# A change to a kernel

A Trainium2 kernel in raw Bass. Each change is traced through the code before it is run; then its result is given, and at the end why.

## The inputs

From the reference program:

~~~python
D_MODEL = 1024
BATCH = 1
SEQ = 128
DEPTH = 2
DEC_BATCH = 1
DEC_SEQ = 256
PAST_LEN = 128
GRID_W = 64
EPS = 1e-6
N_MOD = 6
POOL_GROUPS = 4
POOL_WINDOWS = (2, 4, 8, 16)
POOL_DIM = D_MODEL // 2
POOL_GROUP_DIM = POOL_DIM // POOL_GROUPS
ATT_HEADS = 4
ATT_QK_DIM = 64
ATT_V_DIM = 2 * ATT_QK_DIM
ATT_QK_TOTAL = ATT_HEADS * 2 * ATT_QK_DIM
ATT_DIM = ATT_HEADS * ATT_V_DIM
ROPE_BASE = 10000.0
Q_BLOCK = 128
SSD_DIM = D_MODEL // 2
SSD_HEAD_DIM = 64
SSD_HEADS = SSD_DIM // SSD_HEAD_DIM
SSD_GROUPS = 2
SSD_STATE = 128
SSD_CONV_W = 3
SSD_CHUNK = 128
SSD_XBC_DIM = SSD_DIM + 2 * SSD_GROUPS * SSD_STATE
MIX_DIM = POOL_DIM + ATT_DIM + SSD_DIM
IN_SIZES = (POOL_DIM, ATT_QK_TOTAL, ATT_QK_TOTAL, ATT_DIM, SSD_DIM, SSD_XBC_DIM, 2 * SSD_HEADS)
IN_DIM = sum(IN_SIZES)
FFN_DIM = ((8 * D_MODEL // 3 + 127) // 128) * 128
FFN_CONV_W = 3
kernel_name = 'hybrid_flow_prefix_trunk'
~~~

The reference program's inputs, by name, type and shape:

~~~text
x_prompt: float32 [1, 128, 1024]
x_sample: float32 [1, 256, 1024]
c: float32 [1, 1024]
cache_attn_k: float32 [1, 2, 128, 4, 2, 64]
cache_attn_v: float32 [1, 2, 128, 4, 128]
state_ssd: float32 [1, 2, 2, 8, 64, 128]
c_ctx: float32 [1024]
w_mod: float32 [2, 1024, 6144]
b_mod: float32 [2, 6144]
norm1_g: float32 [2, 1024]
w_in: float32 [2, 1024, 3600]
pool_w: float32 [2, 4, 128, 128]
pool_scale: float32 [2, 512]
att_lambda: float32 [2, 4, 64]
att_subln_g: float32 [2, 128]
ssd_conv_w: float32 [2, 3, 1024]
ssd_conv_b: float32 [2, 1024]
ssd_dt_bias: float32 [2, 2, 8]
ssd_A_log: float32 [2, 2, 8]
ssd_D: float32 [2, 8]
ssd_norm_g: float32 [2, 512]
w_gate: float32 [2, 1024, 3072]
b_gate: float32 [2, 3072]
w_branch: float32 [2, 1536, 1024]
w_out: float32 [2, 1024, 1024]
norm2_g: float32 [2, 1024]
ffn_w_up: float32 [2, 1024, 5632]
ffn_conv_w: float32 [2, 3, 5632]
ffn_conv_b: float32 [2, 5632]
ffn_w_down: float32 [2, 2816, 1024]
final_norm_g: float32 [1024]
~~~

## The kernel

This version passes the check below. Parts that the changes do not touch are left out, as marked.

~~~python
from contextlib import ExitStack
import numpy as np
import concourse.bass as bass
from concourse import mybir
F32 = mybir.dt.float32
F32R = mybir.dt.float32r
ALU = mybir.AluOpType
ACT = mybir.ActivationFunctionType
AX = mybir.AxisListType
P = 128
D = 1024
KT = D // P
DEPTH = 2
SEQ, LAT, PAST = 128, 256, 128
GRID_W = 64
EPS = 1e-6
# ... lines 17 to 22 stand in the diff
QK = 64
SCALE = QK ** -0.5
SSD_H, SSD_P, SSD_G = 8, 64, 2
# ... lines 26 to 30 left out
FT = FFN // P
NEG = -1e30
TINY = 1e-37
XBC, UU, QQ, KK, VV, ZZ, GATE, BRANCH, OUT, UP, DOWN = (
    "xbc", "u", "q", "k", "v", "z", "gate", "branch", "out", "up", "down")
GROUPS = ([(XBC, j) for j in range(8)] + [(UU, j) for j in range(4)] + [(QQ, j) for j in range(4)]
          + [(KK, j) for j in range(4)] + [(VV, c) for c in range(NCH)] + [(ZZ, j) for j in range(4)]
          + [(GATE, j) for j in range(24)] + [(BRANCH, j) for j in range(24)]
          + [(OUT, j) for j in range(8)] + [(UP, j) for j in range(2 * FT)] + [(DOWN, j) for j in range(8)])
NG = len(GROUPS)
G_OF = {g: i for i, g in enumerate(GROUPS)}
BANKS = 4
# ... lines 43 to 45 left out
UNITS = ([(XBC, j, 0) for j in range(8)] + [(UU, j, 0) for j in range(4)] + [(QQ, j, 0) for j in range(4)]
# ... lines 47 to 49 left out
         + [(DOWN, j, c) for j in range(8) for c in range(3)])
NU = len(UNITS)
U_OF = {u: i for i, u in enumerate(UNITS)}
# ... lines 53 to 55 left out
POOLED_SQ = KT - 2
MODT = 6 * KT
MOD_HEAD = 2 * KT
MOD_G2 = 5 * KT
UP0 = U_OF[(UP, 0, 0)]
# ... lines 61 to 68 left out
for _u in range(DEPTH * NU):
# ... lines 70 to 78 left out
def joint_place(u):
    return next((u - u0 for u0 in (0, UP0) if u0 <= u < u0 + JOINT), None)
def updates(u):
    kind, _j, part = UNITS[u]
    return kind == OUT or kind == DOWN and part == 2
def closing_unit(g):
    kind, j = GROUPS[g]
    return U_OF[{VV: (VV, 0, 3), BRANCH: (BRANCH, j - j % 2, 0), DOWN: (DOWN, j, 2)}.get(kind, (kind, j, 0))]
def lo_number(n):
    return LO_NUMBER[n]
def done_after(u):
    kind, j, part = UNITS[u]
# ... lines 91 to 94 left out
    if kind == DOWN:
        return [G_OF[(DOWN, j)]] if part == 2 else []
    return [G_OF[(kind, j)]]
def mod_places():
    tiles = [(l, m) for l in range(DEPTH) for m in range(MODT)][MOD_HEAD:]
# ... lines 100 to 106 stand in the diff
MOD_PLACES = mod_places()
G2_LAST = [max(u for (_l, u), t in MOD_PLACES.items() if t == (lw, MODT - 1)) for lw in range(DEPTH)]
def mod_after(l, u):
    return MOD_PLACES.get((l, u))
MODS = [(l, u) for l in range(DEPTH) for u in range(NU) if mod_after(l, u)]
MOD_NO = {lu: i for i, lu in enumerate(MODS)}
MOD_LEAD = 4
def stream_order():
    order = []
    for n in range(DEPTH * NU + MOD_LEAD):
        if n < DEPTH * NU:
# ... lines 118 to 125 left out
for _u, (_k, _j, _c) in enumerate(UNITS):
    COLS[_u] = P * (DOWN_CUTS[_c][1] - DOWN_CUTS[_c][0]) if _k == DOWN else P * KT
# ... lines 128 to 135 left out
NBIAS = DEPTH * (MODT + KT)
TAB = {}
_at = 0
for _name, _n in (("ident", P), ("eps", 1), ("sel", 16), ("ones", P), ("le", P), ("ge", P), ("gt", P), ("lt", P),
# ... lines 140 to 146 left out
NMISC = 15
NCONV = 8 + 2 * FT
M_DT, M_DTT, M_SM, M_PW, M_ATT, M_SSD, M_N2 = 1, 2, 3, 4, 8, 12, 14
S_TASKS = ((0, 0), (1, 1), (2, 0), (2, 1))
ROTATE_SLOTS = (0, 1, 2, 3, 5, 6)
SLOT_PW, SLOT_X, SLOT_A, SLOT_S, SLOT_Y = 4, 14, 15, 17, 19
SLOT_BD = {4: (0, 1), 7: (2, 3)}
SLOT_WDC = 7
# ... lines 155 to 160 stand in the diff
    return y_ if rest == 0 and 0 <= y_ < NY else None
def norm_number(l, nth):
    return 2 * l + nth - 1
def count(l, per, i):
    return l * per + i + 1
class Steps:
    def __init__(self, eng, sem):
        self.eng, self.sem, self.n = eng, sem, 0
    def then(self, ins):
        ins.then_inc(self.sem, 1)
        self.n += 1
        self.eng.wait_ge(self.sem, self.n)
def tables():
# ... lines 174 to 179 left out
    put("ones", 1.0)
# ... lines 181 to 213 left out
def build(nc, wstream, whead, par, bias, tab, xs, xp, cvec, cvec_rows, kc, vc, st0, fng, y, newk, newv, news):
    ctx = ExitStack()
    with ctx:
        def sb(name, shape, dt=F32, where=ctx):
            return where.enter_context(nc.sbuf_tensor(name, shape, dt))
        def sem(name):
            return ctx.enter_context(nc.semaphore(name))
# ... lines 221 to 227 left out
        with ExitStack() as a:
            gates = sb("gates", [P, 24, T], where=a)
# ... lines 230 to 237 left out
        with ExitStack() as a:
            ah = sb("ah", [P, FT, T], F32R, where=a)
            al = sb("al", [P, FT, T], F32R, where=a)
        with ExitStack() as a:
            junk_front = sb("junk_front", [P, 2, D], where=a)
        with ExitStack() as a:
# ... lines 244 to 246 left out
        with ExitStack() as a:
            head = sb("head", [P, MOD_HEAD, P * KT], where=a)
        sb("main_region", [P, 24 * T + 8 * T + 4 * T + 4 * UW + HEADS * T])
        with ExitStack() as a:
# ... lines 251 to 255 left out
        with ExitStack() as a:
# ... lines 257 to 260 left out
            with ExitStack() as b:
# ... lines 262 to 264 left out
        with ExitStack() as a:
            junk_ffn = sb("junk_ffn", [P, 2, D], where=a)
            sq0 = sb("sq0", [P, KT, T], where=a)
# ... lines 268 to 273 stand in the diff
        sb("mixer_region", [P, 2 * KT * T + 2 * D])
        with ExitStack() as a:
            ada = sb("ada", [P, NCH, 2, 32], where=a)
# ... lines 277 to 279 left out
        th = sb("th", [P, 2, T])
        with ExitStack() as a:
            bd = sb("bd", [P, 4, P], F32R, where=a)
        sqa = sb("sqa", [P, T])
        rs = sb("rs", [P, T])
# ... lines 285 to 287 left out
        mod = sb("mod", [P, MODT, 2])
        macc = sb("macc", [P, MODT, 2])
# ... lines 290 to 308 left out
        with ExitStack() as a:
# ... lines 310 to 314 left out
        fg = sb("fg", [P, KT])
# ... lines 316 to 320 left out
        misc = ctx.enter_context(nc.psum_tensor("misc", [P, 512], F32))
        mix5 = ctx.enter_context(nc.psum_tensor("mix5", [P, 512], F32))
        mix6 = ctx.enter_context(nc.psum_tensor("mix6", [P, 512], F32))
        mix7 = ctx.enter_context(nc.psum_tensor("mix7", [P, 512], F32))
        dtc = gates[:, 13, :]
        end_state = [b[:, :, :].rearrange("p a t -> p (a t)")[:, 0:4 * P] for b in (th, cv)]
        shift_bank = (mix7, mix5, mix7, mix5)
        mz = misc[:, 0:T]
        ring = [cv[:, 0, :], cv[:, 1, :], th[:, 0, :], th[:, 1, :]]
        def prm_(name, i=0, n=1):
            at = PAR[name][0] + i
            return prm[:, at:at + n]
        wdt = prm_("wdt", 0, KT * 16).rearrange("p (k c) -> p k c", k=KT)
        def tab_(name):
            at, n = TAB[name]
            return tb[:, at:at + n]
        ident, ones, le, ge, gt, lt = (tab_(n) for n in ("ident", "ones", "le", "ge", "gt", "lt"))
# ... lines 338 to 350 left out
        fg_in = sem("fg_in")
# ... lines 352 to 361 left out
        mod_used = sem("mod_used")
# ... lines 363 to 369 left out
        misc_done = sem("misc_done")
        att_ss = sem("att_ss")
        z_ss = sem("z_ss")
        zeroed = sem("zeroed")
        sq_done = sem("sq_done")
        sq_sum = sem("sq_sum")
# ... lines 376 to 381 stand in the diff
        x_new = sem("x_new")
        cv_init = sem("cv_init")
        cv_done = sem("cv_done")
# ... lines 385 to 436 left out
        gb_done = sem("gb_done")
        mg_done = sem("mg_done")
# ... lines 439 to 445 stand in the diff
        pool_step = sem("pool_step")
        SP_N1, SP_OP, SP_OT, SP_Z, SP_MG, SP_N2, SP_FF = 0, 8, 12, 16, 20, 28, 36
        NSPLIT = SP_FF + FT
        F_N1, F_MG, F_N2, F_FF = 0, 8, 16, 24
        NFULL = F_FF + FT
# ... lines 451 to 459 left out
        def group_read(eng, l, g):
            kind, j = GROUPS[g]
            s_, per, i = {XBC: (cv_done, NCONV, j), UP: (cv_done, NCONV, 8 + j), UU: (u_in, 4, j), QQ: (qk_in, 8, j),
                          KK: (qk_in, 8, HEADS + j), VV: (v_in, NCH, j), ZZ: (z_done, 4, j), GATE: (g_done, 24, j),
                          BRANCH: (gb_done, 24, j), OUT: (x_new, 16, j), DOWN: (x_new, 16, KT + j)}[kind]
            eng.wait_ge(s_, count(l, per, i))
        def misc_read(eng, l, i):
            if i == 0 or i == M_N2:
                eng.wait_ge(rs_ready, count(l, 2, i == M_N2))
            elif i == M_DT:
                eng.wait_ge(dt_in, l + 1)
            elif i == M_DTT:
                eng.wait_ge(dt_raw, l + 1)
            elif i == M_SM:
                eng.wait_ge(sm_done, l + 1)
            elif i < M_ATT:
                eng.wait_ge(op_done, count(l, 4, i - M_PW))
            elif i < M_SSD:
# ... lines 478 to 482 left out
        def _(sp):
            sp.dma_start(cs[:, :], cvec).then_inc(cs_in, 16)
            sp.dma_start(bm[:, :], bias).then_inc(cs_in, 16)
            sp.dma_start(tb[:, 0:TAB_FIRST], tab[:, 0:TAB_FIRST]).then_inc(ones_in, 16)
            def load_head(j):
                sp.dma_start(head[:, 2 * j:2 * j + 2, :], whead[j].rearrange("p (a c) -> p a c", a=2)) \
                    .then_inc(head_in[j], 16)
            load_head(0)
            sp.dma_start(x[:, :, 0:LAT], xs).then_inc(x_in, 16)
            sp.dma_start(x[:, :, CTX0:T], xp).then_inc(x_in, 16)
            for j in range(1, KT // 2):
                load_head(j)
            for i, (l, kind, u) in enumerate(STREAM):
                if i == JOINT:
                    for j in range(KT // 2, KT):
                        load_head(j)
                    sp.dma_start(tb[:, TAB_FIRST:NTAB], tab[:, TAB_FIRST:NTAB]).then_inc(tab_in, 16)
                if kind == "w":
                    if l or u >= NRAW:
                        wait_lo(sp, l * NU + u - NRAW)
                    sp.dma_start(raw[:, raw_slot(u), 0:COLS[u]], wstream[i, :, 0:COLS[u]]) \
                        .then_inc(raw_in[raw_slot(u)], 16)
                else:
                    n = MOD_NO[l, u]
# ... lines 507 to 512 stand in the diff
            nc.gpsimd.memset(cv[:, :, :], 0.0).then_inc(zeroed, 1)
            nc.gpsimd.memset(cpad[:, :, :], 0.0).then_inc(zeroed, 1)
            def sum_square(j, n):
                if j >= POOLED_SQ:
                    return
                pool.wait_ge(sq_done, KT + (KT - 1) * n + j + 1)
                if j == 0:
                    nc.gpsimd.tensor_copy(sqa[:, :], th[:, 0, :]).then_inc(sq_sum, 1)
                else:
                    pool.wait_ge(sq_sum, POOLED_SQ * n + j)
                    nc.gpsimd.tensor_tensor(sqa[:, :], sqa[:, :], th[:, j % 2, :], ALU.add).then_inc(sq_sum, 1)
# ... lines 524 to 541 left out
            def pooling(l, j):
                tmp = [gates[:, 20:22, :].rearrange("p a t -> p (a t)")[:, 0:UW],
# ... lines 544 to 557 left out
                for (a, b), u0 in zip(SEGS, (ULAT, UCTX)):
# ... lines 559 to 563 left out
                    ins = nc.gpsimd.tensor_tensor(out[:, a:b], out[:, a:b], ut[:, j, u0:u0 + n], ALU.subtract)
# ... lines 565 to 570 left out
            pool.dma_start(fg[:, :], fng).then_inc(fg_in, 16)
            for l in range(DEPTH):
                if l:
                    pool.wait_ge(mod_used, sum(lu[0] < l for lu in MODS))
# ... lines 575 to 577 left out
                for u in range(NU):
                    if u == OUT0:
                        pool.wait_ge(mod_used, sum(lu < (l, UP0) for lu in MODS))
# ... lines 581 to 604 left out
                    if BRANCH0 + 5 <= u < BRANCH0 + 9:
                        for j in (2 * (u - BRANCH0 - 5), 2 * (u - BRANCH0 - 5) + 1):
                            pool.wait_ge(gb_done, count(l, 24, KT + j))
                            nc.gpsimd.tensor_tensor(gates[:, j, :], gates[:, j, :], gates[:, KT + j, :], ALU.add) \
# ... lines 609 to 613 left out
                    if OUT0 <= u < UP0:
                        if u == OUT0:
                            pool.wait_ge(misc_done, count(l, NMISC, 0))
                        sum_square(u - OUT0, norm_number(l, 1))
                    if u == DOWN0 + 2 and l + 1 < DEPTH:
                        pool.wait_ge(h_full, count(l, NFULL, NFULL - 1))
                        load_params(l + 1)
                    if u >= DOWN0 and UNITS[u][2] == 2:
# ... lines 622 to 631 stand in the diff
        @block.tensor
        def _(pe):
            mm = nc.tensor.matmul
            def mean_squares(l, i):
# ... lines 636 to 646 stand in the diff
                        last = mm(acc[2 * v + k // 4][:, P * (k % 4):P * (k % 4) + P],
                                  cpad[:, k, v:v + 1].to_broadcast([P, P]), ident, start=True, stop=True)
                    last.then_inc(rows_made, 1)
            def shift_pair(p):
# ... lines 651 to 654 left out
                for k in range(KT):
                    g = k % 4
                    last = mm(mix6[32 * g:32 * g + 32, 0:2 * P], cpad[:, k, :], head[:, 4 * p:4 * p + 3:2, P * k:P * k + P],
                              start=(k < 4), stop=(k >= 4))
                last.then_inc(part_done, 1)
            def shift_sums(p):
# ... lines 661 to 663 left out
                for i in range(2):
                    last = mm(shift_bank[p][:, 2 * i:2 * i + 2], part[:, P * i:P * i + P], tab_("sel")[:, 0:2],
                              start=True, stop=True)
                last.then_inc(head_done, 1)
            def first_squares():
                for j in range(KT):
                    pe.wait_ge(sq_done, j + 1)
                    last = mm(mz, ones, sq0[:, j, :], start=(j == 0), stop=(j == KT - 1))
                last.then_inc(misc_done, 1)
            def misc_turn(l, i):
                if i:
                    misc_read(pe, l, i - 1)
                elif l:
# ... lines 677 to 681 left out
            def unit(l, u):
# ... lines 683 to 691 left out
                if kind == VV:
                    for c in range(NCH):
                        g = G_OF[(VV, c)]
                        bank = acc[g % BANKS] if part else open_bank(g)
# ... lines 696 to 701 left out
                elif kind == BRANCH:
                    b = j // KT
                    src = ((hh, hl, 0), (hh, hl, 4), (osh, osl, 0))[b]
                    for jj in range(2):
                        g = G_OF[(BRANCH, j + jj)]
                        bank = open_bank(g)
# ... lines 708 to 715 left out
                elif kind == DOWN:
                    g = G_OF[(DOWN, j)]
                    k0, k1 = DOWN_CUTS[part]
                    bank = open_bank(g) if part == 0 else acc[g % BANKS]
# ... lines 720 to 724 left out
                else:
                    g = G_OF[(kind, j)]
                    bank = open_bank(g)
# ... lines 728 to 735 left out
            def joint(l, u0, split0):
# ... lines 737 to 771 left out
                mm(banks[0][:, 0:T], w1, hl[:, KT - 1, :], start=False, stop=True).then_inc(unit_used, 1)
# ... lines 773 to 775 left out
            def time_steps(l):
# ... lines 777 to 784 left out
                last.then_inc(misc_done, 1)
            def time_transposes(l):
# ... lines 787 to 790 left out
                last.then_inc(misc_done, 1)
            def cumulative(l):
# ... lines 793 to 803 left out
                last.then_inc(misc_done, 1)
# ... lines 805 to 899 left out
            def mixers(l, s):
# ... lines 901 to 912 left out
                if SLOT_PW <= s < SLOT_PW + 4:
# ... lines 914 to 916 left out
                    mm(mz, prm_("plw", P * j, P), gates[:, 16 + j, :], start=True, stop=True).then_inc(misc_done, 1)
# ... lines 918 to 921 left out
                if SLOT_A <= s < SLOT_A + HEADS:
# ... lines 923 to 925 left out
                    mm(mz, ones, rst[:, h, :], start=True, stop=True).then_inc(misc_done, 1)
# ... lines 927 to 932 left out
                if SLOT_RMS <= s < SLOT_RMS + 2:
# ... lines 934 to 937 left out
                    mm(mz, ones, rst[:, 2 * g + 1, :], start=False, stop=True).then_inc(misc_done, 1)
# ... lines 939 to 946 left out
            for l in range(DEPTH):
                if l:
                    mean_squares(l, 0)
                for u in range(NU):
                    if u in (0, UP0):
                        if u:
                            mean_squares(l, M_N2)
                        joint(l, u, SP_N2 if u else SP_N1)
                    elif u not in (1, 2, UP0 + 1, UP0 + 2):
# ... lines 956 to 958 left out
            mean_squares(DEPTH, 0)
        @block.scalar
        def _(act):
            af = nc.scalar.activation
            step = Steps(act, act_step)
            eps = tab_("eps")
            def hi(l, u):
                act.wait_ge(raw_in[raw_slot(u)], raw_value(l, u))
                if l * NU + u >= NHL:
                    act.wait_ge(unit_used, l * NU + u - NHL + 1)
# ... lines 969 to 981 stand in the diff
                af(dst, src, ACT.Copy).then_inc(h_hi, 1)
            def ahead(l, u):
                n = l * NU + u + AHEAD
                if n < DEPTH * NU:
                    hi(n // NU, n % NU)
            def affine(b, scale, shift0, j):
                for v, (a0, a1) in enumerate(SEGS):
                    last = af(b[:, a0:a1], b[:, a0:a1], ACT.Identity, bias=mod[:, shift0 + j, v:v + 1],
                              scale=scale[:, j, v:v + 1])
                step.then(last)
            def first_norm():
                for j in range(KT):
                    b = cv[:, j % 2, :]
                    act.wait_ge(h_full, F_N1 + j + 1)
# ... lines 996 to 1000 left out
            def prescale(l, nth):
                scale = sc2 if nth else sc1
                act.wait_ge(scale_ready, KT // 2 + 2 * l + nth)
                if nth:
# ... lines 1005 to 1007 left out
                for j in range(2):
                    for v, (a0, a1) in enumerate(SEGS):
                        last = af(ring[j][:, a0:a1], x[:, j, a0:a1], ACT.Identity, scale=scale[:, j, v:v + 1])
                    last.then_inc(prescaled, 1)
            def norm(l, nth):
# ... lines 1013 to 1021 stand in the diff
                        affine(b, scale, shift0, j)
                        high(l, None, hh[:, j, :], b)
                act.preload_act_table_set(TANH_EXP)
            def shift_part(p):
# ... lines 1026 to 1028 left out
                af(part[:, :], mix6[:, 0:2 * P], ACT.Copy).then_inc(part_in, 1)
            def params(l):
# ... lines 1031 to 1033 left out
                af(eal[:, :], prm_("alog", 0, 16), ACT.Exp)
                af(wd[:, :, 0:16], wdt, ACT.Copy).then_inc(wd_hi, 1)
                act.wait_ge(lam_sum, l + 1)
                af(lams[:, 2:4], lams[:, 0:2], ACT.Exp).then_inc(lam_exp, 1)
            def row_tanh(n, rows, junk):
                act.wait_ge(crow_in, 16 * n)
                for v in range(2):
                    af(junk[:, v, :], rows[:, v, :], ACT.Tanh, scale=0.5).then_inc(crow_tanh, 1)
            def square(n, j):
                act.wait_ge(x_new, KT * n + j + 1)
                if j >= 2:
                    act.wait_ge(sq_sum, POOLED_SQ * n + j - 1)
                af(th[:, j % 2, :], x[:, j, :], ACT.Square).then_inc(sq_done, 1)
            def evac(l, g):
                kind, j = GROUPS[g]
                bank = acc[g % BANKS]
# ... lines 1050 to 1063 left out
                elif kind == UU:
                    act.wait_ge(pads, l + 1)
                    af(ut[:, j, ULAT:ULAT + LAT], bank[:, 0:LAT], ACT.Copy)
                    af(ut[:, j, UCTX:UCTX + SEQ], bank[:, CTX0:T], ACT.Copy).then_inc(u_in, 1)
                elif kind in (QQ, KK):
                    dst = qt[:, j, :] if kind == QQ else kt_[:, j, PAST:PAST + T]
                    af(dst, bank[:, 0:T], ACT.Copy).then_inc(qk_in, 1)
                elif kind == VV:
                    af(vv[:, 1 + j, :], bank[:, :], ACT.Copy).then_inc(v_in, 1)
                elif kind == ZZ:
# ... lines 1074 to 1077 left out
                    af(th[:, j % 2, :], bank[:, 0:T], ACT.Tanh, scale=0.5).then_inc(z_tanh, 1)
                elif kind == GATE:
                    if j >= 16:
                        act.wait_ge(op_done, count(l, 4, 3))
                    if j >= LATE_TILE:
                        act.wait_ge(mod_used, MOD_NO[l, LATE[-1]] + 1)
                    af(gates[:, j, :], bank[:, 0:T], ACT.Tanh, bias=bgh[:, j:j + 1], scale=0.5).then_inc(g_done, 1)
            def conv_silu(l, g):
                kind, j = GROUPS[g]
                n = j if kind == XBC else 8 + j
                if kind == XBC or kind == UP and j % 2 == 0:
                    act.wait_ge(cv_done, count(l, NCONV, n))
                    b_ = j % 2
                    if kind == UP and j:
                        act.wait_ge(h_full, count(l, NFULL, F_FF + j // 2 - 1))
                    af(th[:, b_, :], cv[:, b_, :], ACT.Tanh).then_inc(cv_tanh, 1)
            def probabilities(l, i):
# ... lines 1095 to 1099 left out
                for m_, bank in enumerate((mix5, mix6)):
                    last = af(pr[:, i % 2, m_, 0:nk], bank[:, 0:nk], ACT.Exp, bias=nmb[:, i % 2, m_:m_ + 1],
                              scale=SCALE, accum_out=rsm[:, i % 2, m_:m_ + 1])
                last.then_inc(exp_done, 1)
            def mixers(l, s):
                if 2 <= s < NATT + 2:
# ... lines 1106 to 1110 left out
                    af(ot[:, h, CHUNK0[t]:CHUNK0[t] + P], mix5[:, 3 * P:4 * P], ACT.Copy).then_inc(o_done, 1)
                if 1 <= s < NATT + 1:
# ... lines 1113 to 1117 left out
                    af(at_[:, i % 2, 0:n], mix7[:, 0:n], ACT.Copy).then_inc(at_done, 1)
                if s < NATT:
                    probabilities(l, s)
                if s == 0:
                    act.wait_ge(misc_done, count(l, NMISC, M_DT))
                    af(dtc[0:32, :], mz[0:32, :], ACT.Copy).then_inc(dt_in, 1)
                if s == 2:
                    act.wait_ge(dt_raw, l + 1)
                    step.then(af(dte[:, :], dte[:, :], ACT.Exp))
                    af(dte[:, :], dte[:, :], ACT.Ln, bias=1.0).then_inc(dt_log, 1)
                if s == 3:
                    act.wait_ge(sm_done, l + 1)
                    af(ede[:, :], sm[:, 48:144], ACT.Exp).then_inc(ede_done, 1)
# ... lines 1131 to 1137 left out
                if SLOT_X <= s < SLOT_X + NCH:
# ... lines 1139 to 1141 left out
                    af(bg[:, c, :], mix6[:, :], ACT.Copy).then_inc(xt_in, 1)
                if SLOT_A <= s < SLOT_A + HEADS:
                    h = s - SLOT_A
                    if h == HEADS - 1:
                        act.preload_act_table_set(LN_EXP)
                        act.wait_ge(dt_floor, l + 1)
                        af(dte[:, :], dte[:, :], ACT.Ln).then_inc(ln_done, 1)
                    act.wait_ge(misc_done, count(l, NMISC, M_ATT + h))
                    af(rst[:, h, :], mz, ACT.Copy).then_inc(att_ss, 1)
                    if h == HEADS - 1:
                        act.wait_ge(att_ss, count(l, HEADS, h))
                        step.then(af(rst[:, :, :], rst[:, :, :], ACT.Ln, bias=eps, scale=1.0 / P))
                        af(rst[:, :, :], rst[:, :, :], ACT.Exp, scale=-0.5).then_inc(ors_done, 1)
                if SLOT_S + 2 <= s < SLOT_S + 4:
# ... lines 1156 to 1159 left out
                    af(end_state[k - 2], mix7[:, :], ACT.Copy).then_inc(st_done, 1)
                if scan_task(s) is not None:
# ... lines 1162 to 1169 left out
                    af(ee[:, :, :], ee[:, :, :], ACT.Exp).then_inc(e_done, 1)
# ... lines 1171 to 1174 left out
                if SLOT_RMS <= s < SLOT_RMS + 2:
                    g = s - SLOT_RMS
                    act.wait_ge(misc_done, count(l, NMISC, M_SSD + g))
                    af(rst[:, 2 * g, :], mz, ACT.Copy).then_inc(z_ss, 1)
# ... lines 1179 to 1187 left out
            for v in range(2):
                act.wait_ge(rows_made, v + 1)
                af(crow[:, v, :], rows_ps[:, v, :], ACT.Copy, scale=2.0).then_inc(crow_ready, 1)
            act.wait_ge(x_in, 32)
            act.wait_ge(zeroed, 2)
            for j in range(KT):
                af(sq0[:, j, :], x[:, j, :], ACT.Square).then_inc(sq_done, 1)
            act.preload_act_table_set(LN_EXP)
            act.wait_ge(ones_in, 16)
            for l in range(DEPTH):
# ... lines 1198 to 1210 left out
                for u in range(NU):
                    if u == UP0:
                        inv_rms(l, M_N2, D)
# ... lines 1214 to 1216 left out
                    if u == PREP and l + 1 < DEPTH:
                        params(l + 1)
                    if UNITS[u] in ((OUT, 4, 0), (DOWN, 4, 2)):
# ... lines 1220 to 1230 left out
                    for g in done:
                        kind, j = GROUPS[g]
                        if kind in (XBC, UP):
                            conv_silu(l, g)
                            if kind == UP and j % 2:
                                high(l, F_FF + j // 2, ah[:, j // 2, :], cv[:, 1, :])
# ... lines 1237 to 1242 stand in the diff
                                prescale(l + 1, 0)
                        if kind == BRANCH and j >= 2 * KT:
                            high(l, F_MG + j - 2 * KT, mh[:, j - 2 * KT, :], cv[:, j % 2, :])
# ... lines 1246 to 1263 left out
            inv_rms(DEPTH, 0, D)
        @block.vector
        def _(dve):
            ts, tt, stt = nc.vector.tensor_scalar, nc.vector.tensor_tensor, nc.vector.scalar_tensor_tensor
            step = Steps(dve, dve_step)
            def lo(l, u):
# ... lines 1270 to 1273 left out
                tt(wl[:, s, 0:n], raw[:, raw_slot(u), 0:n], wh[:, s, 0:n].bitcast(F32), ALU.subtract).then_inc(lo_done, 1)
            def low(l, i, dst, src, high_):
                dve.wait_ge(h_hi, count(l, NSPLIT, i))
                tt(dst, src, high_.bitcast(F32), ALU.subtract).then_inc(h_lo, 1)
            def ahead(l, u):
                n = l * NU + u + AHEAD
                if n < DEPTH * NU:
                    lo(n // NU, n % NU)
            def norm(l, nth):
                split0, shift0 = (SP_N2, 3 * KT) if nth else (SP_N1, 0)
# ... lines 1284 to 1289 stand in the diff
                        dve.wait_ge(h_lo, count(l, NSPLIT, split0 + j - 4))
                    tt(ring[j % 4], x[:, j, :], rs[:, :], ALU.mult).then_inc(h_full, 1)
                def low_tile(j):
                    if j >= 2:
                        low(l, split0 + j, hl[:, j, :], ring[j % 4], hh[:, j, :])
                        return
                    dve.wait_ge(h_hi, count(l, NSPLIT, split0 + j))
                    for v, (a0, a1) in enumerate(SEGS):
# ... lines 1298 to 1304 stand in the diff
                    full(j)
                    low_tile(j - 2)
                low_tile(KT - 2)
                low_tile(KT - 1)
            def first_norm(p):
                for j in (2 * p, 2 * p + 1):
# ... lines 1311 to 1313 left out
                    else:
                        dve.wait_ge(rs_ready, 1)
                    tt(cv[:, j % 2, :], x[:, j, :], rs[:, :], ALU.mult).then_inc(h_full, 1)
            def rows_silu(n, rows, junk):
                for v in range(2):
                    dve.wait_ge(crow_tanh, 2 * n + v - 1)
                    stt(out=rows[:, v, :], in0=junk[:, v, :], scalar=1.0, in1=rows[:, v, :], op0=ALU.add,
                        op1=ALU.mult).then_inc(crow_ready, 1)
                dve.wait_ge(crow_ready, 2 * n + 2)
            def modulation(l, u):
# ... lines 1324 to 1327 left out
                junk, rows = (junk_front, crow) if u < MIX0 else (junk_late, crow_late) if u < UP0 else (junk_ffn, crow)
                dve.wait_ge(mod_in[n % NMOD], 16 * (n // NMOD + 1))
                for v in range(2):
                    last = stt(out=junk[:, v, :], in0=rawm[:, n % NMOD, :], scalar=1.0, in1=rows[:, v, :], op0=ALU.mult,
                               op1=ALU.mult, accum_out=macc[:, m, v:v + 1])
                last.then_inc(mod_used, 1)
                dve.wait_ge(mod_used, n + 1)
# ... lines 1335 to 1353 left out
            def scale_pair(p):
# ... lines 1355 to 1357 left out
                tt(mod[:, j0:j1, :], shift_bank[p][:, 0:4].rearrange("p (t v) -> p t v", v=2),
                   bm[:, j0:j1].unsqueeze(2).to_broadcast([P, 2, 2]), ALU.add).then_inc(mod_read, 1)
# ... lines 1360 to 1376 left out
            def taps(l, g):
# ... lines 1378 to 1382 left out
                bank = acc[g % BANKS]
# ... lines 1384 to 1391 left out
            def conv_result(l, g):
# ... lines 1393 to 1401 left out
                else:
                    dve.wait_ge(cv_out, count(l, 8 + FT, 8 + j // 2))
                    dve.wait_ge(cv_done, count(l, NCONV, 8 + j))
                    tt(cv[:, 1, :], th[:, 0, :], cv[:, 1, :], ALU.mult).then_inc(h_full, 1)
            def rotate(l, kind, j):
                b = gates[:, 14 + (kind == KK), 0:LAT]
# ... lines 1408 to 1410 left out
                step.then(nc.vector.stream_shuffle(b, dst, swap))
                tt(dst, dst, cos, ALU.mult)
                step.then(tt(b, b, sin, ALU.mult))
                tt(dst, dst, b, ALU.add).then_inc(qk_done, 1)
            def branch(l, g):
# ... lines 1416 to 1423 left out
                stt(out=gates[:, j, :], in0=gates[:, j, :], scalar=1.0, in1=acc[g % BANKS][:, 0:T],
                    op0=ALU.add, op1=ALU.mult).then_inc(gb_done, 1)
                if b == 2:
# ... lines 1427 to 1429 left out
                        dve.wait_ge(h_hi, count(l, NSPLIT, SP_MG + jj - 2))
                    tt(cv[:, j % 2, :], gates[:, jj, :], gates[:, j, :], ALU.add).then_inc(h_full, 1)
                    low_merged.append(jj)
# ... lines 1433 to 1448 stand in the diff
                nc.vector.reduce_max(mxb[:, i % 2, 0:1], mix5[:, 0:nk], AX.X)
                step.then(nc.vector.reduce_max(mxb[:, i % 2, 1:2], mix6[:, 0:nk], AX.X))
# ... lines 1451 to 1453 left out
            def softmax_mix(l, i):
                nk = PAST + LAT if i % NCH < 2 else SEQ
                dve.wait_ge(exp_done, count(l, NATT, i))
                step.then(nc.vector.reciprocal(rcp[:, 0:2], rsm[:, i % 2, :]))
                step.then(tt(rcp[:, 2:3], rcp[:, 1:2], nlam[:, :], ALU.mult))
                p0, p1 = pr[:, i % 2, 0, 0:nk], pr[:, i % 2, 1, 0:nk]
                step.then(ts(p1, p1, rcp[:, 2:3], None, ALU.mult))
                stt(out=p0, in0=p0, scalar=rcp[:, 0:1], in1=p1, op0=ALU.mult, op1=ALU.add).then_inc(a_done, 1)
            def weighted(l, k):
# ... lines 1463 to 1470 left out
                tt(xw[:, :].rearrange("p (h q) -> p h q", h=SSD_H), xt[:, c, :].rearrange("p (h q) -> p h q", h=SSD_H),
                   w_.unsqueeze(2).to_broadcast([P, SSD_H, SSD_P]), ALU.mult).then_inc(xw_done, 1)
            def enter_state(l, k):
# ... lines 1474 to 1477 left out
                step.then(tt(hst[:, 2 + k, :].rearrange("p (h q) -> p h q", h=SSD_H),
                             hst[:, d, :].rearrange("p (h q) -> p h q", h=SSD_H),
                             tot.unsqueeze(2).to_broadcast([P, SSD_H, SSD_P]), ALU.mult))
                tt(hst[:, 2 + k, :], hst[:, 2 + k, :], mix7[:, :], ALU.add).then_inc(st_done, 1)
# ... lines 1482 to 1521 left out
            def mixers_a(l, s):
                if s < NATT:
                    softmax_max(l, s)
                if s == 1:
                    dve.wait_ge(misc_done, count(l, NMISC, M_DTT))
# ... lines 1527 to 1531 left out
                if s == 3:
                    dve.wait_ge(misc_done, count(l, NMISC, M_SM))
                    nc.vector.tensor_copy(sm[:, :], mz[:, 0:144])
                    step.then(nc.vector.tensor_copy(csh_[0:96, :], mz[0:96, 2 * P:3 * P]))
                    tt(csl[0:96, :], mz[0:96, 2 * P:3 * P], csh_[0:96, :].bitcast(F32), ALU.subtract).then_inc(sm_done, 1)
                if SLOT_PW <= s < SLOT_PW + 4:
                    j = s - SLOT_PW
                    dve.wait_ge(misc_done, count(l, NMISC, M_PW + j))
                    ts(ut[:, j, 0:T], mz, prm_("pscale", j), None, ALU.mult).then_inc(op_done, 1)
# ... lines 1541 to 1623 left out
            for l in range(DEPTH):
# ... lines 1625 to 1646 left out
                for u in range(NU):
# ... lines 1648 to 1669 left out
                    for g in done:
# ... lines 1671 to 1677 left out
                        if kind == ZZ:
                            dve.wait_ge(z_tanh, count(l, 4, j))
                            stt(out=zz[:, j, :], in0=th[:, j % 2, :], scalar=1.0, in1=acc[g % BANKS][:, 0:T],
                                op0=ALU.add, op1=ALU.mult).then_inc(z_done, 1)
                        if kind in (OUT, DOWN):
# ... lines 1683 to 1695 left out
                    if u == MIX0 - 1:
                        summed(l, MOD_HEAD, MOD_HEAD + KT)
                        step.then(ts(g1h[:, :, :], mod[:, 2 * KT:3 * KT, :], 0.5, None, ALU.mult))
                    if u == LATE_DONE:
                        summed(l, MOD_HEAD + KT, MOD_G2)
                        scale_of(sc2, prm_("n2g", 0, KT), 4 * KT).then_inc(scale_ready, 1)
                    if u == G2_LAST[l]:
# ... lines 1703 to 1711 stand in the diff
    c0 = {UU: 0, QQ: 512, KK: 1024, VV: 1536, ZZ: 2048, XBC: 2560}
    w_in, w_gate, w_branch, w_out, w_up, w_down = (_tiles(w) for w in (w_in, w_gate, w_branch, w_out, w_up, w_down))
    out = {}
    for what, n in [("mod", m) for m in range(MODT)] + [("w", u) for u in range(NU)]:
        if what == "mod":
            a = w_mod[:, P * n:P * n + P].T
        else:
# ... lines 1719 to 1722 left out
            elif kind in c0:
                a = w_in[:, :, c0[kind] + P * j:c0[kind] + P * j + P]
            elif kind == GATE:
                a = w_gate[:, :, col]
            elif kind == BRANCH:
# ... lines 1728 to 1730 left out
            elif kind == OUT:
                a = w_out[:, :, col]
            elif kind == UP:
# ... lines 1734 to 1739 left out
def kernel(**inputs):
# ... lines 1741 to 1768 left out
    units = [_stream(*(v[k][l] for k in ("w_in", "w_gate", "w_branch", "w_out", "ffn_w_up", "ffn_w_down", "w_mod")))
# ... lines 1770 to 1804 left out
    yt = res["out_y_dram"].transpose(2, 1, 0).reshape(T, D)
# ... lines 1806 to 1809 left out
~~~

## The check

Each version is built for the chip and then run in the instruction-level simulator with its race detector on. The run must end, and the outputs must be finite and agree with the reference within bounds. A version can fail by a data race, a semaphore race, a deadlock, NaN or inf, wrong values, a read of memory that it has not written, or a refusal by the build. The simulator fills memory that was never written with NaN and refuses most reads of bytes that still belong to an earlier tile.

## Change 1, to the kernel above

~~~diff
--- before.py
+++ after.py
@@ -17,6 +17,7 @@
 CTX0 = LAT
 T = CTX0 + SEQ
 SEGS = ((0, LAT), (CTX0, T))
+(A0, A1), (B0, B1) = SEGS
 CHUNK0 = (0, P, CTX0)
 NCH = 3
 HEADS = 4
@@ -100,7 +101,7 @@
     units = []
     for l in range(DEPTH):
         units += [(l, u) for u in EARLY] + [(l, u) for u in FRONT if u not in ROTATED] + [(l, u) for u in LATE]
-        units += [(l, UP0 + 5 * i + 4) for i in range(MODT - MOD_G2)]
+        units += [(l, UP0 + 5 * i + 7) for i in range(MODT - MOD_G2)]
         if l + 1 < DEPTH:
             units += [(l, DOWN0 + i) for i in range(MOD_HEAD + 2) if i not in (8, 17)]
     return dict(zip(units, tiles, strict=True))
@@ -155,6 +156,8 @@
 POOLING = (UU0 + 4, UU0 + 6, UU0 + 9, UU0 + 12)
 Y_SLOTS = 2
 SLOT_RMS = SLOT_Y + Y_SLOTS * NY + 1
+Y_PAIRS = (KT - 2) // 2
+Y_POOL = KT - 2
 SLOT_SPLIT = U_OF[(GATE, 23, 0)] - MIX0
 def scan_task(s, lag=0):
     y_, rest = divmod(s - lag - SLOT_Y, Y_SLOTS)
@@ -268,6 +271,8 @@
             cpad = sb("cpad", [P, KT, 32], where=a)
             part = sb("part", [P, 2 * P], where=a)
         with ExitStack() as a:
+            yt = sb("yt", [P, KT, T], where=a)
+        with ExitStack() as a:
             mh = sb("mh", [P, KT, T], F32R, where=a)
             ml = sb("ml", [P, KT, T], F32R, where=a)
             crow = sb("crow", [P, 2, D], where=a)
@@ -376,6 +381,9 @@
         sq_last = sem("sq_last")
         prescaled = sem("prescaled")
         rs_ready = sem("rs_ready")
+        sum_half = sem("sum_half")
+        rs_half = sem("rs_half")
+        full_half = sem("full_half")
         h_full = sem("h_full")
         h_hi = sem("h_hi")
         h_lo = sem("h_lo")
@@ -439,7 +447,9 @@
         k_out = sem("k_out")
         v_out = sem("v_out")
         st_out = sem("st_out")
+        y_scaled = sem("y_scaled")
         y_ready = sem("y_ready")
+        y_pooled = sem("y_pooled")
         y_out = sem("y_out")
         dve_step = sem("dve_step")
         act_step = sem("act_step")
@@ -507,6 +517,14 @@
                     if n >= NMOD:
                         sp.wait_ge(mod_used, n - NMOD + 1)
                     sp.dma_start(rawm[:, n % NMOD, :], wstream[i, :, :]).then_inc(mod_in[n % NMOD], 16)
+            for i in range(Y_PAIRS):
+                sp.wait_ge(y_ready, i + 1)
+                sp.dma_start(y[:, 2 * i:2 * i + 2, :], yt[:, 2 * i:2 * i + 2, :]).then_inc(y_out, 16)
+            sp.wait_ge(y_pooled, 1)
+            sp.dma_start(y[:, Y_POOL, :], yt[:, Y_POOL, :]).then_inc(y_out, 16)
+            sp.wait_ge(y_ready, Y_PAIRS + 1)
+            sp.dma_start(y[:, KT - 1, :], yt[:, KT - 1, :]).then_inc(y_out, 16)
+            sp.wait_ge(y_out, 16 * (Y_PAIRS + 2))
         @block.gpsimd
         def _(pool):
             step = Steps(pool, pool_step)
@@ -622,10 +640,9 @@
                         if u == DOWN0 + 2:
                             pool.wait_ge(misc_done, count(l, NMISC, M_N2))
                         sum_square(UNITS[u][1], norm_number(l + 1, 0))
-            for j in range(KT):
-                pool.wait_ge(y_ready, j + 1)
-                pool.dma_start(y[:, j, :], gates[:, j, :]).then_inc(y_out, 16)
-            pool.wait_ge(y_out, 16 * KT)
+            pool.wait_ge(y_scaled, Y_POOL + 1)
+            pool.wait_ge(rs_ready, 2 * DEPTH + 1)
+            nc.gpsimd.tensor_tensor(yt[:, Y_POOL, :], yt[:, Y_POOL, :], rs[:, :], ALU.mult).then_inc(y_pooled, 1)
             pool.wait_ge(st_out, 32 * DEPTH)
             pool.wait_ge(k_out, 16 * DEPTH)
             pool.wait_ge(v_out, 16 * DEPTH)
@@ -636,11 +653,16 @@
                 n = norm_number(l, i == M_N2)
                 misc_turn(l, i)
                 pe.wait_ge(sq_sum, POOLED_SQ * (n + 1))
-                mm(mz, ones, sqa[:, :], start=True, stop=False)
-                pe.wait_ge(sq_done, KT + (KT - 1) * (n + 1))
-                mm(mz, ones, th[:, (KT - 2) % 2, :], start=False, stop=False)
-                pe.wait_ge(sq_last, n + 1)
-                mm(mz, ones, th[:, (KT - 1) % 2, :], start=False, stop=True).then_inc(misc_done, 1)
+                for v, (a0, a1) in enumerate(SEGS):
+                    mm(mz[:, a0:a1], ones, sqa[:, a0:a1], start=True, stop=False)
+                    if v == 0:
+                        pe.wait_ge(sq_done, KT + (KT - 1) * (n + 1))
+                    mm(mz[:, a0:a1], ones, th[:, (KT - 2) % 2, a0:a1], start=False, stop=False)
+                    pe.wait_ge(sq_last, 2 * n + v + 1)
+                    last = mm(mz[:, a0:a1], ones, th[:, (KT - 1) % 2, a0:a1], start=False, stop=True)
+                    if v == 0:
+                        last.then_inc(sum_half, 1)
+                last.then_inc(misc_done, 1)
             def conditioning_rows():
                 for v in range(2):
                     for k in range(KT):
@@ -969,13 +991,21 @@
                 s, n = (l * NU + u) % NHL, COLS[u]
                 af(wh[:, s, 0:n], raw[:, raw_slot(u), 0:n], ACT.Copy).then_inc(hi_done, 1)
             def inv_rms(l, i, n):
-                act.wait_ge(misc_done, count(l, NMISC, i))
+                if i == 0 and l == 0:
+                    act.wait_ge(misc_done, count(l, NMISC, i))
+                    step.then(af(rs[:, :], mz, ACT.Ln, bias=eps, scale=1.0 / n))
+                    af(rs[:, :], rs[:, :], ACT.Exp, scale=-0.5).then_inc(rs_ready, 1)
+                    return
                 if i:
                     act.wait_ge(h_full, count(l, NFULL, F_N1 + KT - 1))
-                elif l:
+                else:
                     act.wait_ge(h_full, count(l - 1, NFULL, F_N2 + KT - 1))
-                step.then(af(rs[:, :], mz, ACT.Ln, bias=eps, scale=1.0 / n))
-                af(rs[:, :], rs[:, :], ACT.Exp, scale=-0.5).then_inc(rs_ready, 1)
+                act.wait_ge(sum_half, norm_number(l, i == M_N2) + 1)
+                step.then(af(rs[:, A0:A1], mz[:, A0:A1], ACT.Ln, bias=eps, scale=1.0 / n))
+                af(rs[:, A0:A1], rs[:, A0:A1], ACT.Exp, scale=-0.5).then_inc(rs_half, 1)
+                act.wait_ge(misc_done, count(l, NMISC, i))
+                step.then(af(rs[:, B0:B1], mz[:, B0:B1], ACT.Ln, bias=eps, scale=1.0 / n))
+                af(rs[:, B0:B1], rs[:, B0:B1], ACT.Exp, scale=-0.5).then_inc(rs_ready, 1)
             def high(l, full, dst, src):
                 if full is not None:
                     act.wait_ge(h_full, count(l, NFULL, full))
@@ -1013,9 +1043,14 @@
                 scale, shift0 = (sc2, 3 * KT) if nth else (sc1, 0)
                 for j in range(KT):
                     b = ring[j % 4]
-                    act.wait_ge(h_full, count(l, NFULL, (F_N2 if nth else F_N1) + j))
+                    if j == 0:
+                        act.wait_ge(full_half, norm_number(l, nth) + 1)
+                    else:
+                        act.wait_ge(h_full, count(l, NFULL, (F_N2 if nth else F_N1) + j))
                     if j < 2:
                         for v, (a0, a1) in enumerate(SEGS):
+                            if j == 0 and v:
+                                act.wait_ge(h_full, count(l, NFULL, (F_N2 if nth else F_N1) + j))
                             last = af(hh[:, j, a0:a1], b[:, a0:a1], ACT.Identity, bias=mod[:, shift0 + j, v:v + 1])
                         last.then_inc(h_hi, 1)
                     else:
@@ -1237,6 +1272,11 @@
                         if kind in (OUT, DOWN):
                             if j < KT - 1:
                                 square(2 * l + (kind == DOWN), j)
+                            if kind == DOWN and l + 1 == DEPTH and j < KT - 1:
+                                if j == 0:
+                                    act.wait_ge(fg_in, 16)
+                                    act.wait_ge(mod_used, len(MODS))
+                                af(yt[:, j, :], x[:, j, :], ACT.Copy, scale=fg[:, j:j + 1]).then_inc(y_scaled, 1)
                             if (kind, j) == (OUT, 2):
                                 prescale(l, 1)
                             if (kind, j) == (DOWN, KT - 2) and l + 1 < DEPTH:
@@ -1284,6 +1324,12 @@
                 def full(j):
                     if j < 2:
                         dve.wait_ge(prescaled, 2 * norm_number(l, nth) + j + 1)
+                        if j == 0:
+                            dve.wait_ge(rs_half, norm_number(l, nth) + 1)
+                            tt(ring[0][:, A0:A1], ring[0][:, A0:A1], rs[:, A0:A1], ALU.mult).then_inc(full_half, 1)
+                            dve.wait_ge(rs_ready, 2 * l + nth + 1)
+                            tt(ring[0][:, B0:B1], ring[0][:, B0:B1], rs[:, B0:B1], ALU.mult).then_inc(h_full, 1)
+                            return
                         tt(ring[j], ring[j], rs[:, :], ALU.mult).then_inc(h_full, 1)
                         return
                     if j >= 4:
@@ -1298,7 +1344,6 @@
                         last = stt(out=hl[:, j, a0:a1], in0=ring[j][:, a0:a1], scalar=mod[:, shift0 + j, v:v + 1],
                                    in1=hh[:, j, a0:a1].bitcast(F32), op0=ALU.add, op1=ALU.subtract)
                     last.then_inc(h_lo, 1)
-                dve.wait_ge(rs_ready, 2 * l + nth + 1)
                 full(0)
                 full(1)
                 for j in range(2, KT):
@@ -1433,16 +1478,22 @@
             def update(l, g):
                 kind, j = GROUPS[g]
                 group_done(dve, l, g)
+                n = 2 * l + (kind == DOWN)
                 for v, (a0, a1) in enumerate(SEGS):
                     gate = g1h[:, j, v:v + 1] if kind == OUT else mod[:, 5 * KT + j, v:v + 1]
                     last = stt(out=x[:, j, a0:a1], in0=acc[g % BANKS][:, a0:a1], scalar=gate, in1=x[:, j, a0:a1],
                                op0=ALU.mult, op1=ALU.add)
-                last.then_inc(x_new, 1)
-                n = 2 * l + (kind == DOWN)
-                if j == KT - 1:
-                    dve.wait_ge(sq_sum, POOLED_SQ * (n + 1))
-                    dve.wait_ge(x_new, KT * (n + 1))
-                    tt(th[:, j % 2, :], x[:, j, :], x[:, j, :], ALU.mult).then_inc(sq_last, 1)
+                    if j < KT - 1:
+                        continue
+                    if v:
+                        last.then_inc(x_new, 1)
+                        dve.wait_ge(x_new, KT * (n + 1))
+                    else:
+                        step.then(last)
+                        dve.wait_ge(sq_sum, POOLED_SQ * (n + 1))
+                    tt(th[:, j % 2, a0:a1], x[:, j, a0:a1], x[:, j, a0:a1], ALU.mult).then_inc(sq_last, 1)
+                if j < KT - 1:
+                    last.then_inc(x_new, 1)
             def softmax_max(l, i):
                 nk = PAST + LAT if i % NCH < 2 else SEQ
                 dve.wait_ge(s_done, count(l, NATT, i))
@@ -1703,9 +1754,12 @@
                         summed(l, MOD_G2, MODT)
             dve.wait_ge(fg_in, 16)
             dve.wait_ge(rs_ready, 2 * DEPTH + 1)
-            for j in range(KT):
-                stt(out=gates[:, j, :], in0=x[:, j, :], scalar=fg[:, j:j + 1], in1=rs[:, :], op0=ALU.mult,
-                    op1=ALU.mult).then_inc(y_ready, 1)
+            for i in range(Y_PAIRS):
+                dve.wait_ge(y_scaled, 2 * i + 2)
+                b = yt[:, 2 * i:2 * i + 2, :]
+                tt(b, b, rs[:, :].unsqueeze(1).to_broadcast([P, 2, T]), ALU.mult).then_inc(y_ready, 1)
+            stt(out=yt[:, KT - 1, :], in0=x[:, KT - 1, :], scalar=fg[:, KT - 1:KT], in1=rs[:, :], op0=ALU.mult,
+                op1=ALU.mult).then_inc(y_ready, 1)
 def _tiles(a):
     return a.reshape(-1, P, a.shape[-1]).transpose(1, 0, 2)
 def _stream(w_in, w_gate, w_branch, w_out, w_up, w_down, w_mod):
~~~

### Trace

**1. The hunks, in order.**
- Names (A0, A1) = (0, 256), (B0, B1) = (256, 384).
- Eight modulation tiles move from UP0+5i+4 to UP0+5i+7.
- Y_PAIRS = 3, Y_POOL = 6.
- `yt` [P, 8, 384] is laid over the start of the region that holds `junk_ffn`, `sq0` and `mh`.
- Six semaphores are added: sum_half, rs_half, full_half, y_scaled, y_ready's neighbour y_pooled (y_ready itself was there), which makes five new names in all.
- SP stores y. GpSimd scales tile 6 and no longer stores.
- PE `mean_squares` is split by segment into `mz[:, 0:256]` and `mz[:, 256:384]`, both in bank `misc`.
- ACT `inv_rms` is split the same way, and `norm` starts tile 0 on full_half.
- ACT writes `yt` tiles 0 to 6 in the last DOWN phase.
- DVE `full(0)` is split, and the leading rs_ready wait moves inside it.
- DVE `update` splits tile 7, and sq_last now counts two per norm.
- The DVE tail multiplies three pairs and tile 7.

**2. Modulation places.** FFN is 2816, so FT = 22 and there are 44 UP units. The eight places are UP0+7, +12, up to +42. DOWN0 = UP0+44 begins the other list, so no key repeats, and the tile count for `strict=True` is unchanged. `G2_LAST` is derived from the map and becomes UP0+42. The first DOWN update comes at DOWN0+2, after `summed(l, MOD_G2, MODT)`. The first modulation use of `junk_ffn` moves later, away from the OUT matmuls that read `mh`. The body of `stream_order` is left out. The gap from 42 to 44 is no tighter than the consecutive DOWN places that follow it.

**3. sq_last.** Norm n = 0 is OUT of layer 0. Tile 7 gives two increments, and PE waits for 2n+v+1 = 1 and 2. At n = 1 it waits for 3 and 4, and at the last, n = 3, for 7 and 8. DVE alone increments it, in order. For v=0, `step.then(last)` precedes the square of x's first half. `dve.wait_ge(sq_sum, POOLED_SQ * (n + 1))` then frees `th[:, 1]` from GpSimd's read of tile 5. For v=1, `last.then_inc(x_new, 1)` and the wait for KT*(n+1) cover the read of x. Counts and data order hold.

**4. PE halves, has_written.** The first group writes columns 0:256 with start, middle and stop. The second group's start=True clears the bits of the whole 2 KiB bank, as the Trainium skill's PSUM page says. The first group has already ended and only bits are cleared, so its sums remain. The values are right.

**5. PE halves against ACT.** Can ACT read the first half while PE writes the second? PE, v=0: `last.then_inc(sum_half, 1)`. Next on PE, with no wait between, is `mm(mz[:, a0:a1], ones, sqa[:, a0:a1], start=True, stop=False)` at 256:384, then the `th[:, 0]` product. The wait on sq_done stands only under v == 0, so these two run at once. The third product waits for sq_last = 2n+2.

ACT: `act.wait_ge(sum_half, norm_number(l, i == M_N2) + 1)`, then `af(rs[:, A0:A1], mz[:, A0:A1], ACT.Ln, ...)`. For n = 0 that wait is met at 1. The h_full wait before it concerns an earlier norm and has long been met. Only `act.wait_ge(misc_done, ...)` orders ACT after PE's second half, and it stands after both first-half activations.

`misc` is one [P, 512] fp32 tensor, which is one 2 KiB bank. Both sides touch all 128 partitions, hence all four quadrants. The columns are disjoint, but the PSUM page states that a TensorE write and a ScalarE read in one bank and quadrant collide even at disjoint columns, and that nothing in the hardware arbitrates. PE has no wait on rs_half and ACT has no wait on PE's second half. The pair stays unordered in bank `misc`.

**6. When they meet.** The second half's first product issues right behind the increment that wakes ACT. ACT streams 256 columns. Two fp32 products of 128 columns are ready immediately, and a third comes when DVE finishes its second square. Overlap is likely at each of norms 0, 1, 2 and 3, and no semaphore forbids it. If the check of a bank conflict went by bytes alone it would stay silent here. The Trainium skill does not say how the simulator judges it.

**7. rs and the ring.** rs_half counts n+1 and DVE waits for the same. The first norm takes the early return and touches neither rs_half nor sum_half. Old readers of rs are closed by the h_full waits for F_N1+7 or F_N2+7. `full(0)` multiplies its first half after rs_half, then waits for rs_ready at 2l+nth+1. That same wait precedes `full(2)`, which overwrites `th[:, 0]`, so PE's reads of th have finished. On ACT, tile 0 waits for full_half before half A and for h_full before half B. h_hi is attached to the last half, and DVE's low tile waits for it.

**8. yt.** Who else owns those bytes? `junk_ffn` is closed by `act.wait_ge(mod_used, len(MODS))` before tile 0. `sq0` was read at the start. `mh` was read by OUT of layer 1, and `square` has waited for an x_new of a DOWN update, which lies behind those matmuls on PE. fg is covered by fg_in. ACT writes tiles 0 to 6, seven y_scaled increments. DVE waits for 2, 4, 6 and GpSimd for 7, so every multiply finds its tile. `ACT.Copy` with a per-partition scale fits the operand form that the ScalarE page gives; Copy's own handling in the builder is not printed. GpSimd's operands are all SBUF.

**9. Tail.** rs_ready reaches 2*2+1 = 5, and both DVE and GpSimd wait for it. SP stores pairs at y_ready 1, 2, 3, tile 6 at y_pooled 1 and tile 7 at y_ready 4. Five stores give 80, which matches `16 * (Y_PAIRS + 2)`, and only the full total is awaited. DVE's tile 7 reads x after its own x_new wait. No cycle appears, since SP reaches these waits only after its stream.

**10. Weighing.** Counts, aliases and values close. What stays open is step 5: ACT's Ln on `mz[:, A0:A1]` beside PE's products into `mz[:, B0:B1]` in one bank, first possible at norm 0 of layer 0. The expectation is a PSUM bank conflict; should the detector compare only bytes, the version would pass.

Verdict before the run: it fails with a data race (chance of passing: 42 in 100).

### Result

The version failed with a data race.

~~~text
PsumBankConflict: PSUM bank conflict (core 0): Activation READ(misc) and the earlier PE WRITE(misc) both use PSUM bank 4, partitions 0-31, and nothing orders them: the earlier instruction is PE instruction #1996 and engine Activation is only synchronized with PE instructions through #1993.
Prior Instruction I-3482 :  PE Matmult wait:S[sq_last]>=2 out=[dt.float32@misc_set+256:[[512, 128], [1, 128]]] in=[dt.float32@th_set+640:[[768, 128], [1, 128]], dt.float32@tb_set+145:[[1629, 128], [1, 128]]] start_tensor_calc=False stop_tensor_calc=True tile_size=(128, 128) tile_position=(0, 0)  update:S[misc_done]++1
Current Instruction I-10002 : ACT Activation wait:S[sum_half]>=1 out=[dt.float32@rs_set:[[384, 128], [1, 256]]] in=[dt.float32@misc_set:[[512, 128], [1, 256]], dt.float32@tb_set+128:[[1629, 128], [1, 1]], 0.0009765625, 0] func=ActivationFunctionType.Ln  update:S[act_step]++1
~~~

## Trying a fix

Step 5 found this fault. PE #1996 (I-3482), waiting for sq_last >= 2, writes `misc_set+256`, while Activation I-10002 reads columns 0 to 255 after sum_half >= 1 and knows PE only through #1993. The repair can order that read before the second half's products; rs_half already marks its completion.

~~~diff
--- before.py
+++ after.py
@@ -655,4 +655,6 @@
                 pe.wait_ge(sq_sum, POOLED_SQ * (n + 1))
                 for v, (a0, a1) in enumerate(SEGS):
+                    if v:
+                        pe.wait_ge(rs_half, n + 1)
                     mm(mz[:, a0:a1], ones, sqa[:, a0:a1], start=True, stop=False)
                     if v == 0:
~~~

ACT raises rs_half only after its first Ln has completed, so all three second-half products follow that read, and misc_done orders the second read after them. rs_half rises once per split norm, matching n + 1 for n = 0 to 3. ACT needs only sum_half and older h_full counts to get there, so no cycle is visible. The main risk is a later fault in the moved modulation tiles or the yt tail that this stop hid. Chance of passing: 82 in 100.

The patched version passed the check.

The run confirms that the added `rs_half` wait orders ACT's first read of `misc` before PE's second-half products, and the kernel then passes; the patched version was not run on a chip. The patch cures the fault. It gives up the overlap of those products with ACT's first Ln and Exp. Waiting past the Exp is slightly more than the bank needs: a wait on the Ln's `act_step` increment would do. The new sites in the `yt` tail passed only together with the rest. The try names only `sum_half` and older `h_full` counts as what ACT needs; ACT must also get through its earlier program, part of which is left out. That the added wait closes no cycle therefore rests on the run having ended.

## Why change 1 failed

The deciding rule stands in the message and in the Trainium skill's PSUM page: accesses of two engines must be ordered per bank and 32-partition quadrant, whatever the columns. Before change 1, ACT waited for `misc_done` ahead of its only Ln, so PE's whole group was finished. A chip would be harmed wherever the two accesses overlap in time: the page measured this pairing as raising `PSUM_COLLISION`, with colliding reads mostly returning wrong data.

The trace in hindsight. Step 5 decided it: it found the bank, the pair and the missing order. Step 1 is false in two places. "Six semaphores are added" should be five (sum_half, rs_half, full_half, y_scaled, y_pooled), as the sentence's own end says. "Eight modulation tiles move" should be eight per layer, sixteen over DEPTH = 2. The result settles the doubt of steps 6 and 10: the checker goes by bank and partitions, not bytes. Step 2 rested partly on left-out `stream_order` lines, and step 8 left the builder's handling of `ACT.Copy` with a tensor scale open. The patched version leaves both places as they were, so its pass answers them for the check. No second fault was named.

To carry over. When a PSUM reduction is split by columns so that another engine may start on the first part, check that every later matmul that writes the same bank and quadrant is ordered against that read, on one side of it or the other; disjoint columns do not help, while a different bank or quadrant does.
